# A change to a kernel

A Trainium2 kernel in Tile. Each change is traced through the code before it is run; then its result is given, and at the end why.

## The inputs

From the reference program:

~~~python
D_MODEL = 1024
BATCH = 1
SEQ = 256
DEPTH = 2
CHUNK = 64
Q_BLOCK = 128
HEAD_DIM = 64
N_BRANCHES = 4
BRANCH_WIDTH = 4 * HEAD_DIM
DIFF_HEADS = 4
DIFF_DH = HEAD_DIM // 2
CHUNK_HEADS = 4
BAND_PREV = 8
REL_CLIP = 128
MLA_HEADS = 4
MLA_Q_LORA = D_MODEL // 4
MLA_KV_LORA = D_MODEL // 8
MLA_NOPE = HEAD_DIM
MLA_ROPE = HEAD_DIM // 2
MLA_V = HEAD_DIM
ROPE_BASE = 10000.0
FOX_HEADS = 4
T5_BUCKETS = 32
T5_MAX_DIST = 128
N_GROUPS = 4
EXPERTS_PER_GROUP = 8
N_EXPERTS = N_GROUPS * EXPERTS_PER_GROUP
TOP_K = 2
D_EXPERT = D_MODEL // 2
MOE_BLOCK = 256
DEEPNORM_ALPHA = (2 * DEPTH) ** 0.25
DEEPNORM_BETA = (8 * DEPTH) ** -0.25
NORM_EPS = 1e-5
NEG_INF = -1e30
IN_SPLITS = (
    DIFF_HEADS * HEAD_DIM, DIFF_HEADS * HEAD_DIM, DIFF_HEADS * HEAD_DIM,
    CHUNK_HEADS * HEAD_DIM, CHUNK_HEADS * HEAD_DIM, CHUNK_HEADS * HEAD_DIM,
    MLA_Q_LORA, MLA_KV_LORA, MLA_ROPE,
    FOX_HEADS * HEAD_DIM, FOX_HEADS * HEAD_DIM, FOX_HEADS * HEAD_DIM, FOX_HEADS,
)
~~~

The reference program's inputs, by name, type and shape:

~~~text
x: float32 [1, 256, 1024]
ln_in_g: float32 [1024]
ln_in_b: float32 [1024]
t5_table: float32 [32, 4]
w_in: float32 [2, 1024, 2724]
b_forget: float32 [2, 4]
diff_lambda: float32 [2, 4, 32]
diff_norm_g: float32 [2, 64]
chunk_rel_bias: float32 [2, 257, 4]
mla_q_norm_g: float32 [2, 256]
mla_kv_norm_g: float32 [2, 128]
mla_w_uq: float32 [2, 256, 384]
mla_w_ukv: float32 [2, 128, 512]
w_gate: float32 [2, 4, 1024, 1024]
b_gate: float32 [2, 4, 1024]
w_branch: float32 [2, 4, 256, 1024]
w_out: float32 [2, 1024, 1024]
ln1_g: float32 [2, 1024]
ln1_b: float32 [2, 1024]
router_group_w: float32 [2, 1024, 4]
router_group_b: float32 [2, 4]
router_expert_w: float32 [2, 1024, 32]
router_expert_b: float32 [2, 32]
expert_w1: float32 [2, 32, 1024, 512]
expert_w3: float32 [2, 32, 1024, 512]
expert_w2: float32 [2, 32, 512, 1024]
ln2_g: float32 [2, 1024]
ln2_b: float32 [2, 1024]
~~~

## The kernel

This version passes the check below. Parts that the changes do not touch are left out, as marked.

~~~python
import math
import numpy as np
import concourse.bass as bass
import concourse.tile as tile
from concourse import mybir
from concourse.bass import ds
F32 = mybir.dt.float32
I32 = mybir.dt.int32
AF = mybir.ActivationFunctionType
OP = mybir.AluOpType
AX = mybir.AxisListType
L, S, D = 2, 256, 1024
DIN = 2724
NE, FE = 32, 512
C = 64
ALPHA = (2 * L) ** 0.25
EPS = 1e-5
NEG = -1e30
F32R = mybir.dt.float32r
RING, LATE, LATER = 4, 3, 3
STAGE, GT = 2, 2
ORDER = (2, 3, 0, 1)
T5_BUCKETS, T5_MAX = 32, 128
def t5_bucket(rel):
    nb = T5_BUCKETS // 2
    max_exact = nb // 2
    n = np.abs(rel)
    nf = np.maximum(n, 1).astype(np.float32)
    large = max_exact + (np.log(nf / np.float32(max_exact)) / np.float32(math.log(T5_MAX / max_exact))
                         * np.float32(nb - max_exact)).astype(np.int32)
    return np.where(rel > 0, nb, 0) + np.where(n < max_exact, n, np.minimum(large, nb - 1))
_C = {}
# ... lines 33 to 52 left out
def pack(parts):
    off = 0
    for k, a in parts.items():
        _C[k] = (off, a.shape[1])
        off += a.shape[1]
    return np.concatenate(list(parts.values()), 1)
def rsqrt(nc, pool, v, n):
    b = pool.tile([128, n], I32, name="rs_b")
    y = pool.tile([128, n], F32, name="rs_y")
    a = pool.tile([128, n], F32, name="rs_a")
    vh = pool.tile([128, n], F32, name="rs_v")
# ... lines 64 to 66 left out
    for _ in range(3):
        if n == 1:
            nc.vector.scalar_tensor_tensor(a, y, y, vh, op0=OP.mult, op1=OP.mult)
        else:
            nc.vector.tensor_tensor(a, y, y, op=OP.mult)
            nc.vector.tensor_tensor(a, a, vh, op=OP.mult)
        nc.vector.scalar_tensor_tensor(y, a, 1.5, y, op0=OP.add, op1=OP.mult)
    return y
class Ring:
    def __init__(self, jobs):
        self.jobs, self.tiles, self.home, self.slots, self.next = jobs, {}, {}, [], 0
    def add(self, pool, n, late=None):
        self.slots += [(pool, late)] * n
        self.fill()
    def remove(self, pool):
        self.slots = [s for s in self.slots if s[0] is not pool]
    def fill(self):
        while self.next < len(self.jobs):
            key, job = self.jobs[self.next]
            slot = next((s for s in self.slots if s[1] is None or key[:2] in [(s[1], w) for w in ("w1", "w3", "w2")]), None)
            if slot is None:
                return
            self.slots.remove(slot)
            self.home[key] = slot
            self.tiles[key] = slot[0].tile([128, 4096], F32, name="wslot")
            job(self.tiles[key])
            self.next += 1
    def __getitem__(self, key):
        return self.tiles[key]
    def free(self, *keys):
        for key in keys:
            del self.tiles[key]
            self.slots.append(self.home.pop(key))
        self.fill()
def program(tc, I, out):
# ... lines 102 to 104 left out
    PS = bass.MemoryType.PSUM
    const = ctx.enter_context(tc.tile_pool(name="const", bufs=1))
    ringp = ctx.enter_context(tc.tile_pool(name="ring", bufs=RING))
    small = ctx.enter_context(tc.tile_pool(name="small", bufs=2))
    def pool_(**kw):
        return tc.tile_pool(reuse_waits="tile", **kw)
    def bcast(src, n):
        return bass.AP(tensor=src.tensor, offset=src.offset, ap=[[0, 128], [1, n]])
    def load_gb(i, pool, tags, queue=nc.gpsimd, **kw):
        gb = []
        for j, tag in enumerate(tags):
            t = pool.tile([128, 2 * D // len(tags)], F32, name="gb", tag=tag, **kw)
            n = t.shape[1]
            queue.dma_start(t, bcast(I["lnrows"][i, n * j:n * j + n], n))
            gb += [t[:, c:c + 512] for c in range(0, n, 512)]
        return gb[:2], gb[2:]
    h = const.tile([128, 2, D], F32, name="h")
    nc.sync.dma_start(h[:, 0], I["x"][0:128])
    nc.scalar.dma_start(h[:, 1], I["x"][128:256])
    cp = const.tile([128, I["params"].shape[1]], F32, name="cp")
    first = sum(_C["ln0"])
    nc.gpsimd.dma_start(cp[:, :first], I["params"][:, :first])
    nc.scalar.dma_start(cp[:, first:], I["params"][:, first:])
    def K(name):
        o, n = _C[name]
        return cp[:, o:o + n]
    ident, uinc, ustr = K("ident"), K("uinc"), K("ustr")
    ones = const.tile([128, 128], F32, name="ones")
# ... lines 133 to 135 left out
    def cols(src, *ranges):
        def job(t):
            n = sum(b - a for a, b in ranges)
            tv = t[:, :8 * n].rearrange("p (k f) -> p k f", k=8)
            sv = src.rearrange("(p k) f -> p k f", k=8)
            o = 0
            for a, b in ranges:
                nc.sync.dma_start(tv[:, :, o:o + b - a], sv[:, :, a:b])
                o += b - a
        return job
    def rows_kp(src, a, b):
        def job(t):
            n = b - a
            nc.sync.dma_start(t[:, :8 * n].rearrange("p (k f) -> p k f", k=8),
                              src[:, a:b].rearrange("(k p) f -> p k f", p=128))
        return job
    def branches(l, n0, n1):
        def job(t):
            tv = t.rearrange("p (n k f) -> p n k f", n=2, k=2)
            for i, n in enumerate((n0, n1)):
                nc.sync.dma_start(tv[:, i], w_br[l, n].rearrange("(k p) f -> p k f", p=128))
        return job
    def flat(src, k):
        def job(t):
            nc.sync.dma_start(t, src.rearrange("(p k) f -> p (k f)", k=k))
        return job
    def pair_halves(ka, a, kb, b, axis):
        held = []
        def half(t, src, i):
            k = src.shape[0] // 128
            n = 4096 // k // 2
            s = (slice(None), slice(None), slice(n * i, n * i + n)) if axis else (slice(None), slice(k // 2 * i, k // 2 * i + k // 2))
            nc.sync.dma_start(t.rearrange("p (k f) -> p k f", k=k)[s], src.rearrange("(p k) f -> p k f", k=k)[s])
        def first(t):
            held.append(t)
            half(t, a, 0)
        def second(t):
            half(t, b, 0)
            half(held[0], a, 1)
            half(t, b, 1)
        return [(ka, first), (kb, second)]
    jobs = []
    for l in range(L):
        wi = w_in[l]
        def gates(n):
            return [((l, "g", n, a), cols(w_gate[l, n], (512 * a, 512 * a + 512))) for a in range(2)]
# ... lines 182 to 187 left out
        for i in range(NE // 2 + 1):
            if i < NE // 2:
                jobs += [((l, "w1", 2 * i), flat(w1[l, 2 * i], 8)), ((l, "w3", 2 * i), flat(w3[l, 2 * i], 8))]
            if i:
                e = 2 * i - 2
                if i < NE // 2:
                    jobs += [((l, "w2", e), flat(w2[l, e], 4)), ((l, "w2", e + 1), flat(w2[l, e + 1], 4))]
                else:
                    jobs += pair_halves((l, "w2", e), w2[l, e], (l, "w2", e + 1), w2[l, e + 1], 1)
            if i < NE // 2:
                e = 2 * i + 1
                if e < NE - 1:
                    jobs += [((l, "w1", e), flat(w1[l, e], 8)), ((l, "w3", e), flat(w3[l, e], 8))]
                else:
                    jobs += pair_halves((l, "w1", e), w1[l, e], (l, "w3", e), w3[l, e], 0)
    ring = Ring(jobs)
    ring.add(ringp, 1)
    def norm(t, src, st, act=False):
        mv = small.tile([128, 2], F32, name="ln_mv")
        nc.vector.bn_aggr(mv, st)
        v = small.tile([128, 1], F32, name="ln_v")
        nc.vector.tensor_scalar(v, mv[:, 1:2], EPS, None, op0=OP.add)
        y = rsqrt(nc, small, v, 1)
        nm = small.tile([128, 1], F32, name="ln_nm")
        nc.vector.scalar_tensor_tensor(nm, mv[:, 0:1], -1.0, y, op0=OP.mult, op1=OP.mult)
        nc.scalar.activation(h[:, t, 0:512], src[0], AF.Identity, bias=nm, scale=y)
        if act:
            nc.scalar.activation(h[:, t, 512:1024], src[1], AF.Identity, bias=nm, scale=y)
        else:
            nc.vector.tensor_scalar(h[:, t, 512:1024], src[1], mv[:, 0:1], y, op0=OP.subtract, op1=OP.mult)
    def halves(t):
        return [h[:, t, 512 * a:512 * a + 512] for a in range(2)]
    def affine(t, g, b, *engines):
        for a in range(2):
            s = slice(512 * a, 512 * a + 512)
            e = engines[a % len(engines)]
            e.tensor_tensor(h[:, t, s], h[:, t, s], g[a], op=OP.mult)
            e.tensor_tensor(h[:, t, s], h[:, t, s], b[a], op=OP.add)
    def turn(psum, k0, ts):
        hv = h.rearrange("t a (p k) -> t a k p", k=8)
        n = 4 // len(ts)
        ps = psum.tile([128, n, 128 * len(ts)], F32, name="tp")
        for i, t in enumerate(ts):
            for k in range(n):
                nc.tensor.transpose(ps[:, k, 128 * i:128 * i + 128], hv[:, t, k0 + k], ident)
        return ps
    def residual_ffn(acc, t):
        for a in range(2):
            nc.tensor.matmul(acc[t][a], K("alpha"), halves(t)[a], start=True, stop=False, skip_group_check=True)
    late_stack = [contextlib.ExitStack() for _ in range(L)]
    moe_small = ctx.enter_context(tc.tile_pool(name="moe_small", bufs=1))
    for t in range(2):
        st = small.tile([128, 2, 6], F32, name="ln_st")
        for a in range(2):
            nc.vector.bn_stats(st[:, a], halves(t)[a])
        norm(t, halves(t), st)
    def derive(l, dv):
        lam_init = 0.8 - 0.6 * math.exp(-0.3 * l)
        hbg = const.tile([128, 32], F32, name=f"hbg{l}")
        nc.vector.tensor_scalar(hbg, K(f"cols{l}")[:, 0:32], 0.5, None, op0=OP.mult)
        lp = small.tile([128, 2, 32], F32, name="lp")
        lr = dv[:, l, 0:128].rearrange("p (a b d) -> p a b d", a=2, b=2)
        nc.vector.tensor_tensor(lp, lr[:, :, 0], lr[:, :, 1], op=OP.mult)
        ls = small.tile([128, 2], F32, name="ls")
        nc.vector.tensor_reduce(ls, lp, axis=AX.X, op=OP.add)
        nc.scalar.activation(ls, ls, AF.Exp)
        nlam = const.tile([128, 1], F32, name=f"nlam{l}")
        nc.vector.scalar_tensor_tensor(nlam, ls[:, 1:2], -lam_init, ls[:, 0:1], op0=OP.add, op1=OP.subtract)
        dg = const.tile([128, 64], F32, name=f"dg{l}")
# ... lines 257 to 259 left out
    def mixing(l):
# ... lines 261 to 266 left out
        p1 = c3.enter_context(pool_(name=f"att{l}", bufs=1, side="right"))
        p2 = c3.enter_context(pool_(name=f"attb{l}", bufs=2, side="right"))
        c4 = c2.enter_context(contextlib.ExitStack())
        mm = c4.enter_context(pool_(name=f"mm{l}", bufs=3, space=PS))
# ... lines 271 to 275 left out
        uq = p1.tile([128, 2, 384], F32, name="uq")
        nc.sync.dma_start(uq, I["mla_w_uq"][l].rearrange("(k p) f -> p k f", p=128))
        ukv = p1.tile([128, 512], F32, name="ukv")
# ... lines 279 to 281 left out
        def rel_bias(g, queue):
            B = p1.tile([128, 4, 256], F32, name="rB")
            queue.dma_start(B, bass.AP(tensor=g.tensor, offset=g.offset, ap=[[1, 128], [384, 4], [1, 256]]))
            nc.gpsimd.memset(B[0:64, :, 0:64], NEG)
            return B
        tB = rel_bias(I["t5g"], nc.sync)
        if l == 0:
            dv = p1.tile([128, L, 192], F32, name="dv")
            nc.scalar.dma_start(dv, I["derive"])
        hThi = h8.tile([128, 8, 256], F32R, name="hThi", tag="h8")
        hTlo = h8.tile([128, 8, 256], F32R, name="hTlo", tag="h8")
        def w8(n, *key):
            return ring[(l, *key)][:, :8 * n].rearrange("p (k f) -> p k f", k=8)
        def split(w):
            w, room, engine = w if isinstance(w, tuple) else (w, None, nc.vector)
            a, b = w.shape[1:]
            big = a * b > 512
            hi, lo = [room[:, i].rearrange("p (a b) -> p a b", a=a) for i in range(2)] if room is not None else [stage.tile([128, 1024 if big else 512], F32R, name=name + "12"[big], bufs=STAGE if big else 1)
                      [:, :a * b].rearrange("p (a b) -> p a b", a=a) for name in ("hi", "lo")]
            nc.scalar.activation(hi, w, AF.Copy)
            engine.tensor_tensor(lo, w, hi.bitcast(F32), op=OP.subtract)
            return hi, lo
        class Stream:
            def __init__(self, *gens):
                def chain():
                    for g in gens:
                        yield from g
                self.gen = chain()
                self.parts = split(next(self.gen))
            def step(self, n=1):
                for _ in range(n):
                    if self.parts is not None:
                        try:
                            w = self.gen.send(self.parts)
                        except StopIteration:
                            self.parts = None
                            return
                        self.parts = split(w)
            def drain(self):
                while self.parts is not None:
                    self.step()
        def three(ps, st, mv, start, stop):
            nc.tensor.matmul(ps, st[0], mv[0], start=start, stop=False)
            nc.tensor.matmul(ps, st[0], mv[1], start=False, stop=False)
            nc.tensor.matmul(ps, st[1], mv[0], start=False, stop=stop)
        def lin_T(W, c0):
            ps = mm.tile([128, 2, 256], F32, name="mm")
            for j in range(2):
                hi, lo = yield W[:, :, c0 + 128 * j:c0 + 128 * j + 128]
                for k in range(8):
                    three(ps[:, j], (hi[:, k], lo[:, k]), (hThi[:, k], hTlo[:, k]), k == 0, k == 7)
            return ps
        def lin_N(W, n, engine=nc.vector):
            out = [mm.tile([128, 512], F32, name="mm") for _ in range(2)]
            for k0 in range(0, 8, 2):
                hi, lo = yield W[:, k0:k0 + 2, :n], None, nc.vector if k0 > 2 else engine
                for t in range(2):
                    ts = slice(128 * t, 128 * t + 128)
                    for k in range(2):
                        three(out[t][:, :n], (hThi[:, k0 + k, ts], hTlo[:, k0 + k, ts]), (hi[:, k], lo[:, k]),
                              k0 + k == 0, k0 + k == 7)
            return out
        def qk_T(W, scale, out):
            qk = p1.tile([128, 2, 2, 256], F32, name="qk", bufs=4)
            ps = yield from lin_T(W, 0)
            nc.scalar.activation(qk[:, 0], ps, AF.Copy, scale=scale)
            ps = yield from lin_T(W, 256)
            nc.vector.tensor_copy(qk[:, 1], ps)
            out += [qk[:, 0], qk[:, 1]]
        oTs = {}
        def attention(n, qk, bias, v, diff=False):
            if diff:
                halves = [((f, f + 2), [[(0, 2 * f), (2, 2 * f + 4)], [(1, 2 * f + 1), (3, 2 * f + 5)]]) for f in (0, 1)]
            else:
                halves = [((0, 1, 2, 3), [[(0, 0), (2, 2)], [(1, 1), (3, 3)]])]
            po = None
            kb = ((0, 0), (1, 0), (1, 1))
            for heads, banks in halves:
                P = p1.tile([128, 4, 384], F32, name="P", tag="s6", bufs=3)
                mx = small.tile([128, 2, 4], F32, name="mx")
                sm = small.tile([128, 2, 4], F32, name="sm")
                rs = small.tile([128, 2, 4], F32, name="rs")
                for t in range(2):
                    nk = 128 * (t + 1)
                    tiles = [lgp.tile([128, 2, nk], F32, name="lg") for _ in banks]
# ... lines 367 to 379 left out
                if diff:
                    c1 = small.tile([128, 2, 2], F32, name="c1")
                    nc.vector.tensor_scalar(c1, rs[:, :, 1:4:2], nlam, None, op0=OP.mult)
                    for hh in range(2):
                        for t in range(2):
                            sl = slice(0, 128) if t == 0 else slice(128, 384)
                            nc.vector.tensor_scalar(P[:, 2 * hh + 1, sl], P[:, 2 * hh + 1, sl], c1[:, t, hh:hh + 1],
                                                    None, op0=OP.mult)
# ... lines 388 to 391 left out
                if po is None:
                    po = op_.tile([128, 2, 4, 64], F32, name="po")
                nh = len(heads)
                for b, (t, kt) in enumerate(kb):
                    ps = tp.tile([128, 4, 128], F32, name="tp")
                    for hh in range(nh):
                        nc.tensor.transpose(ps[:, hh], P[:, 2 * hh if diff else hh, 128 * b:128 * b + 128], ident)
                    PT = p2.tile([128, 4, 128], F32, name="PT")
                    if b == 1:
                        nc.scalar.activation(PT[:, :nh], ps[:, :nh], AF.Copy)
                    else:
                        nc.vector.tensor_copy(PT[:, :nh], ps[:, :nh])
                    yield
# ... lines 405 to 407 left out
            o = p1.tile([128, 2, 4, 64], F32, name="o")
            if not diff:
                nc.vector.tensor_tensor(o, po, rs[:, :, :, None].to_broadcast([128, 2, 4, 64]), op=OP.mult)
            else:
                nc.scalar.activation(o, po, AF.Copy)
                sq = p1.tile([128, 2, 4, 64], F32, name="sq")
                nc.vector.tensor_tensor(sq, o, o, op=OP.mult)
                ss = small.tile([128, 8], F32, name="dss")
                nc.vector.tensor_reduce(ss, sq.rearrange("p a b d -> p (a b) d"), axis=AX.X, op=OP.add)
                v8 = small.tile([128, 8], F32, name="v8")
# ... lines 418 to 422 left out
            ps = tp.tile([128, 2, 2, 128], F32, name="tp")
# ... lines 424 to 427 left out
            hi = op0.tile([128, 2, 256], F32R, name="oThi")
            lo = op0.tile([128, 2, 256], F32R, name="oTlo")
# ... lines 430 to 434 left out
        def m_lin():
            mla["ps"] = yield from lin_N(w8(416, "m"), 416, nc.gpsimd if l else nc.vector)
        def m_norm():
            cab = p1.tile([128, 1600], F32, name="cab", tag="s6", bufs=3)
            ca = cab[:, 0:832].rearrange("p (t d) -> p t d", t=2)
            cqT = cab[:, 832:1600].rearrange("p (b t) -> p b t", b=3)
            ss = small.tile([128, 2, 2], F32, name="mss")
            junk = p1.tile([128, 256], F32, name="junk", tag="o")
# ... lines 443 to 449 left out
            v4 = small.tile([128, 4], F32, name="mv4")
# ... lines 451 to 457 left out
            for t in range(2):
                ps = tp.tile([128, 4, 128], F32, name="tp")
# ... lines 460 to 466 left out
        def f_lin():
            yield from qk_T(w8(512, "fqk"), 64 ** -0.5, fqk)
            ring.free((l, "fqk"))
            W = w8(260, "fv")
            fv = p1.tile([128, 2, 4, 64], F32, name="v", bufs=4)
            fx = small.tile([128, 2, 4], F32, name="fx")
            for t, ps in enumerate((yield from lin_N(W, 260))):
                nc.scalar.activation(fv[:, t].rearrange("p a d -> p (a d)"), ps[:, :256], AF.Copy)
                nc.vector.tensor_tensor(fx[:, t], ps[:, 256:260], rows[:, 0:4], op=OP.add)
            ring.free((l, "fv"))
            fox.update(v=fv, x=fx)
        def m_qkv():
            qkn = p1.tile([128, 2, 2, 4, 96], F32, name="qkn", tag="s6", bufs=3)
            q_n, k_n = qkn[:, 0], qkn[:, 1]
            mvv = p1.tile([128, 2, 4, 64], F32, name="v", bufs=4)
            rab = p1.tile([128, 2, 2, 4, 2, 16], F32, name="rab", tag="sq")
# ... lines 483 to 486 left out
            def rope(dst, src, t, nh, a, b):
                X = src.rearrange("p g (s d) -> p g s d", s=2)
                Y = dst.rearrange("p g (s d) -> p g s d", s=2)
                nc.vector.tensor_tensor(a, X, cs[:, t, None, None, :].to_broadcast([128, nh, 2, 16]), op=OP.mult)
                nc.vector.tensor_tensor(b, X, sn[:, t, None, None, :].to_broadcast([128, nh, 2, 16]), op=OP.mult)
                nc.vector.tensor_tensor(Y[:, :, 0], a[:, :, 0], b[:, :, 1], op=OP.subtract)
                nc.vector.tensor_tensor(Y[:, :, 1], b[:, :, 0], a[:, :, 1], op=OP.add)
            mqT = p1.tile([96, 4, 256], F32, name="mqT", tag="qk", bufs=4)
            mkT = p1.tile([96, 4, 256], F32, name="mkT", tag="qk", bufs=4)
            for t in range(2):
                ts = slice(128 * t, 128 * t + 128)
                ps = lgp.tile([128, 512], F32, name="lg")
# ... lines 499 to 502 left out
                ps = lgp.tile([128, 512], F32, name="lg")
# ... lines 504 to 507 left out
                kr = small.tile([128, 1, 32], F32, name="kr")
                a1 = small.tile([128, 1, 2, 16], F32, name="kra")
                b1 = small.tile([128, 1, 2, 16], F32, name="krb")
# ... lines 511 to 513 left out
            for t in range(2):
                ts = slice(128 * t, 128 * t + 128)
                for src, dst in ((q_n, mqT), (k_n, mkT)):
                    ps = tp.tile([128, 4, 128], F32, name="tp")
# ... lines 518 to 521 left out
            mB = p1.tile([128, 256], F32, name="mB")
# ... lines 523 to 528 left out
        def f_att():
            fx, fv = fox["x"], fox["v"]
            nl = small.tile([128, 8], F32, name="nl")
            na = small.tile([128, 8], F32, name="na")
# ... lines 533 to 539 left out
            nlb = p1.tile([128, 8, 128], F32, name="nlb", tag="s6", bufs=3)
            nc.vector.tensor_copy(nlb, nl[:, :, None].to_broadcast([128, 8, 128]))
            yield
            pcum = op_.tile([128, 2, 4], F32, name="po")
# ... lines 544 to 546 left out
            cum = small.tile([128, 2, 4], F32, name="cum")
            nc.vector.tensor_copy(cum, pcum)
            fB = p1.tile([128, 4, 384], F32, name="fB", tag="s6", bufs=3)
            for hh in range(4):
                ps = lgp.tile([128, 2, 128], F32, name="lg")
# ... lines 552 to 559 left out
                if hh % 2:
                    yield
            yield from attention(3, qk64(*fqk), lambda m, t: fB[:, m, 0:128] if t == 0 else fB[:, m, 128:384], fv)
        def qk64(q, k):
            def f(m, t, nk):
                b = 64 * (m % 2)
                return q[b:b + 64, m // 2, 128 * t:128 * t + 128], k[b:b + 64, m // 2, :nk]
            return f
        dqk, cqk, dcv = [], [], []
        def d_lin():
            yield from qk_T(w8(512, "dqk"), 32 ** -0.5, dqk)
            ring.free((l, "dqk"))
        def dc_lin():
            W = w8(512, "dcv")
            dcv.extend(p1.tile([128, 2, 4, 64], F32, name="v", bufs=4) for _ in range(2))
            for t, ps in enumerate((yield from lin_N(W, 512))):
                nc.scalar.activation(dcv[0][:, t].rearrange("p a d -> p (a d)"), ps[:, :256], AF.Copy)
                nc.vector.tensor_copy(dcv[1][:, t].rearrange("p a d -> p (a d)"), ps[:, 256:])
            ring.free((l, "dcv"))
            yield from qk_T(w8(512, "cqk"), 64 ** -0.5, cqk)
            ring.free((l, "cqk"))
        def qk32(m, t, nk):
            b = 32 * (m % 4)
            return dqk[0][b:b + 32, m // 4, 128 * t:128 * t + 128], dqk[1][b:b + 32, m // 4, :nk]
        def unit():
            return p0.tile([128, 2, 256], F32, name="mg", bufs=4)
        mg, parts = [], []
        def gate(n):
            i = ORDER.index(n)
            br = ring[(l, "br", i // 2)].rearrange("p (n k f) -> p n k f", n=2, k=2)
            for a in range(2):
                W = w8(512, "g", n, a)
                for j2 in range(2):
                    pg = yield from lin_T(W, 256 * j2)
                    gt = p0.tile([128, 2, 256], F32, name="gt", bufs=GT)
# ... lines 595 to 599 left out
                    pb = lgp.tile([128, 2, 256], F32, name="lg")
# ... lines 601 to 611 left out
                    else:
                        nc.vector.tensor_tensor(gt, mg[u], gt, op=OP.add)
                        if u < 3:
                            both = mgs.tile([128, 2, 2, 256], F32R, name="mgs", bufs=3)
                            mhi, mlo = both[:, 0], both[:, 1]
                        else:
                            mhi, mlo = [p0.tile([128, 2, 256], F32R, name="mgp", tag="mg", bufs=4) for _ in range(2)]
# ... lines 619 to 624 left out
        def weave(stream, steps, n=1):
            for _ in steps:
                stream.step(n)
        s = Stream(m_lin(), f_lin(), d_lin())
        ln = K(f"ln{2 * l}")
        for k0 in range(0, 8, 2):
            ps = turn(tp, k0, (0, 1))
            full = p2.tile([128, 2, 256], F32, name="full", tag="PT")
            for k in range(2):
                g, b = ln[:, k0 + k:k0 + k + 1], ln[:, 8 + k0 + k:9 + k0 + k]
                nc.scalar.activation(hThi[:, k0 + k], ps[:, k], AF.Identity, bias=b, scale=g)
                if k0 % 4:
                    nc.scalar.activation(full[:, k], ps[:, k], AF.Identity, bias=b, scale=g)
                else:
                    nc.vector.tensor_scalar(full[:, k], ps[:, k], g, b, op0=OP.mult, op1=OP.add)
            nc.vector.tensor_tensor(hTlo[:, k0:k0 + 2], full, hThi[:, k0:k0 + 2].bitcast(F32), op=OP.subtract)
        while "ps" not in mla:
            s.step()
        weave(s, m_norm())
        if l == 0:
            with tc.issue_after(mla["last"].ins):
                derived.extend(derive(i, dv) for i in range(L))
        hbg, nlam, dg = derived[l]
        weave(s, m_qkv())
        s.drain()
        s = Stream(dc_lin())
        weave(s, f_att())
        s.drain()
        s = Stream(gate(2))
        weave(s, attention(0, qk32, lambda m, t: tB[:, m // 2, back[t]], dcv[0], diff=True))
        s.drain()
        cB = rel_bias(I["crb"][l], nc.gpsimd)
        s = Stream(gate(3))
        weave(s, attention(1, qk64(*cqk), lambda m, t: cB[:, m, back[t]], dcv[1]))
        s.drain()
        c3.close()
        latep = late_stack[l].enter_context(pool_(name=f"late{l}", bufs=LATE, side="right"))
        mgs = c2.enter_context(pool_(name=f"mgs{l}", bufs=1, side="right"))
        ring.add(latep, LATE, l)
        gb = load_gb(2 * l, mgs, ("mgs", "mgs"), bufs=3)
        for t in range(2):
            affine(t, *gb, nc.gpsimd)
        sts = [small.tile([128, 2, 6], F32, name="ln_st") for _ in range(2)]
        def residual(t, a, ps):
            hs = h[:, t, 512 * a:512 * a + 512]
            nc.vector.scalar_tensor_tensor(hs, hs, ALPHA, ps, op0=OP.mult, op1=OP.add)
            nc.vector.bn_stats(sts[t][:, a], hs)
        def w_out_lin():
            gb1 = load_gb(1 + 2 * l, op0, ("oThi", "oTlo", "oThi", "oTlo"))
            rooms = [h8.tile([128, 2, D], F32R, name="room", tag="h8") for _ in range(2)]
            def part(ps, t, u, hi, lo):
                ts = slice(128 * t, 128 * t + 128)
                for k in range(2):
                    three(ps[t], [x[:, k, ts] for x in parts[u]], (hi[:, k], lo[:, k]), u + k == 0, u + k == 4)
            W = w8(512, "o", 0)
            ps = [mm.tile([128, 512], F32, name="mm") for _ in range(2)]
            for u in range(4):
                hi, lo = yield W[:, 2 * u:2 * u + 2]
                for t in range(2):
                    part(ps, t, u, hi, lo)
            for t in range(2):
                residual(t, 0, ps[t])
            W = w8(512, "o", 1)
            ps = [lgp.tile([128, 512], F32, name="lg") for _ in range(2)]
            wu = []
            for u in range(4):
                wu.append((yield W[:, 2 * u:2 * u + 2] if u < 2 else (W[:, 2 * u:2 * u + 2], rooms[u - 2], nc.vector)))
                part(ps, 0, u, *wu[-1])
            ring.free((l, "o", 0), (l, "o", 1))
            for t in range(2):
                if t:
                    for u in range(4):
                        part(ps, 1, u, *wu[u])
                residual(t, 1, ps[t])
                norm(t, halves(t), sts[t], t == 0)
            return gb1
        def tail():
            fin.append((yield from w_out_lin()))
        ln = K(f"ln{2 * l + 1}")
        rb = K(f"rb{l}")[0:40]
        ps = op_.tile([40, 1], F32, name="po")
        for k in range(8):
            nc.tensor.matmul(ps, rw[:, k], ln[:, 8 + k:9 + k], start=k == 0, stop=k == 7)
        nc.vector.tensor_tensor(rb, rb, ps, op=OP.add)
        nc.vector.tensor_tensor(rw, rw, ln[:, 0:8, None].to_broadcast([128, 8, 40]), op=OP.mult)
        fin = []
        Stream(gate(0), gate(1), tail()).drain()
        lg = moe_small.tile([128, 2, 40], F32, name="rlg")
        c4.close()
        moe = contextlib.ExitStack()
        accp = moe.enter_context(pool_(name=f"acc{l}", bufs=1, space=PS))
        acc = [[accp.tile([128, 512], F32, name=f"acc{t}{a}") for a in range(2)] for t in range(2)]
        order = c2.enter_context(contextlib.ExitStack())
        order.enter_context(tc.manual_schedule(engines={mybir.EngineType.PE}))
        for t in range(2):
            zT = h8.tile([128, 8, 128], F32, name="zT", tag="h8")
            pr = op_.tile([40, 128], F32, name="po")
            for k0, ps in [(k0, turn(tp, k0, (t,))) for k0 in (0, 4)]:
                if t and k0:
                    nc.vector.tensor_copy(zT[:, k0:k0 + 4], ps)
                else:
                    nc.scalar.activation(zT[:, k0:k0 + 4], ps, AF.Copy)
                for k in range(k0, k0 + 4):
                    nc.tensor.matmul(pr, rw[:, k], zT[:, k], start=k == 0, stop=k == 7)
            affine(t, *fin[0], nc.gpsimd)
            lT = h8.tile([40, 128], F32, name="lT", tag="h8")
            nc.scalar.activation(lT, pr, AF.Identity, bias=rb)
            ps = tp.tile([128, 40], F32, name="tp")
            nc.tensor.transpose(ps, lT, ident[0:40, 0:40])
            nc.vector.tensor_copy(lg[:, t], ps)
        residual_ffn(acc, 0)
        c2.close()
        laterp = late_stack[l].enter_context(pool_(name=f"later{l}", bufs=LATER, side="right"))
        ring.add(laterp, LATER, l)
        return lg, (latep, laterp), moe, acc
    def routing(lg, pool, psp):
        V = nc.vector
        U32 = mybir.dt.uint32
        pair = pool.tile([128, 2, 2, 32], F32, name="pair")
        OH = pool.tile([128, 2, 32], F32, name="OH")
        vals = []
        for t in range(2):
            gv = pool.tile([128, 8], F32, name=f"gv{t}")
            gi = pool.tile([128, 8], U32, name=f"gi{t}")
            V.max(gv, lg[:, t, 0:8])
            V.max_index(gi, gv, lg[:, t, 0:8])
            el = pool.tile([128, 32], F32, name=f"el{t}")
            V.tensor_tensor(el, K("group"), gi[:, 0:1].to_broadcast([128, 32]), op=OP.not_equal)
            V.scalar_tensor_tensor(el, el, NEG, lg[:, t, 8:40], op0=OP.mult, op1=OP.add)
            ev = pool.tile([128, 8], F32, name=f"ev{t}")
            ei = pool.tile([128, 8], U32, name=f"ei{t}")
            V.max(ev, el)
            V.max_index(ei, ev, el)
            V.tensor_tensor(pair[:, t], K("iota32")[:, None, :].to_broadcast([128, 2, 32]),
                            ei[:, 0:2, None].to_broadcast([128, 2, 32]), op=OP.is_equal)
            V.tensor_tensor(OH[:, t], pair[:, t, 0], pair[:, t, 1], op=OP.add)
            vals.append((gv, el, ev))
        pp = psp.tile([128, 2, 32], F32, name="px")
        nc.tensor.matmul(pp[:, 0], ustr, OH[:, 0], start=True, stop=True)
        nc.tensor.matmul(pp[:, 1], ones, OH[:, 0], start=True, stop=False)
        nc.tensor.matmul(pp[:, 1], ustr, OH[:, 1], start=False, stop=True)
        pos = pool.tile([128, 2, 32], F32, name="pos")
        V.scalar_tensor_tensor(pos, pp, 1.0, OH, op0=OP.add, op1=OP.mult)
        return pos, OH, pair, vals
    def gates_of(lg, pair, vals, pool):
        V = nc.vector
        G = pool.tile([128, 2, 32], F32, name="G")
        for t, (gv, el, ev) in enumerate(vals):
            neg = pool.tile([128, 2], F32, name="neg")
            V.tensor_scalar(neg[:, 0:1], gv[:, 0:1], -1.0, None, op0=OP.mult)
            V.tensor_scalar(neg[:, 1:2], ev[:, 0:1], -1.0, None, op0=OP.mult)
            ex = pool.tile([128, 32], F32, name="ex")
            sm = pool.tile([128, 2], F32, name="gsm")
            nc.scalar.activation(ex[:, 0:4], lg[:, t, 0:4], AF.Exp, bias=neg[:, 0:1], accum_out=sm[:, 0:1])
            nc.scalar.activation(ex, el, AF.Exp, bias=neg[:, 1:2], accum_out=sm[:, 1:2])
            e2 = pool.tile([128, 2], F32, name="e2")
            nc.scalar.activation(e2, ev[:, 0:2], AF.Exp, bias=neg[:, 1:2])
            V.reciprocal(sm, sm)
            V.tensor_scalar(e2, e2, sm[:, 1:2], None, op0=OP.mult)
            den = pool.tile([128, 1], F32, name="den")
            V.tensor_tensor(den, e2[:, 0:1], e2[:, 1:2], op=OP.add)
            V.reciprocal(den, den)
            V.tensor_scalar(e2, e2, sm[:, 0:1], den, op0=OP.mult, op1=OP.mult)
            V.tensor_scalar(G[:, t], pair[:, t, 0], e2[:, 0:1], None, op0=OP.mult)
            V.scalar_tensor_tensor(G[:, t], pair[:, t, 1], e2[:, 1:2], G[:, t], op0=OP.mult, op1=OP.add)
        return G
    def overflow_list(OH, pool, psp):
        V = nc.vector
        nb = S // C - 1
        T = psp.tile([128, 2, 32], F32, name="T")
        for t in range(2):
            nc.tensor.matmul(T[:32, 0, 0:1], OH[:, t], ones[:, 0:1], start=t == 0, stop=t == 1)
        act = pool.tile([32, nb], F32, name="act")
        cnt = pool.tile([32, 2], F32, name="cnt")
        yield
        V.tensor_copy(cnt[:, 0:1], T[:32, 0, 0:1])
        V.tensor_scalar(act, K("over")[0:32], cnt[:, 0:1], None, op0=OP.is_lt)
        sel = pool.tile([32, 3, nb, 8], F32, name="sel")
        lin = pool.tile([32, 24], F32, name="lin")
        V.tensor_reduce(cnt[:, 1:2], act, axis=AX.X, op=OP.add)
        nc.tensor.matmul(T[:32, 1, 0:1], ustr[0:32, 0:32], cnt[:, 1:2], start=True, stop=True)
        yield
        rk = pool.tile([32, nb], F32, name="rk")
        V.tensor_scalar(rk, K("iota1")[0:32, 0:nb], T[:32, 1, 0:1], None, op0=OP.add)
        V.tensor_tensor(sel[:, 0], K("iota1")[0:32, None, 0:8].to_broadcast([32, nb, 8]),
                        rk[:, :, None].to_broadcast([32, nb, 8]), op=OP.is_equal)
        V.tensor_tensor(sel[:, 2], sel[:, 0], act[:, :, None].to_broadcast([32, nb, 8]), op=OP.mult)
        V.tensor_scalar(sel[:, 0], sel[:, 2], K("iota32c")[0:32], None, op0=OP.mult)
        V.tensor_tensor(sel[:, 1], sel[:, 2], K("over")[0:32, :, None].to_broadcast([32, nb, 8]), op=OP.mult)
        V.tensor_reduce(lin[:, 0:16].rearrange("p (a i) -> p a i", a=2), sel[:, 0:2].rearrange("p a b i -> p a i b"),
                        axis=AX.X, op=OP.add)
        V.tensor_copy(lin[:, 16:17], cnt[:, 1:2])
        pl = psp.tile([128, 32], F32, name="T")
        nc.tensor.matmul(pl[:, 0:17], ones[0:32], lin[:, 0:17], start=True, stop=True)
        lst = pool.tile([128, 17], I32, name="lst")
        V.tensor_copy(lst, pl[:, 0:17])
        before = pool.tile([128, 8], F32, name="before")
        V.tensor_copy(before, pl[:, 8:16])
        yield lst, before
    def experts(l, lg, late, c2, acc):
        p1 = c2.enter_context(pool_(name=f"moe{l}", bufs=1))
        p2 = c2.enter_context(pool_(name=f"moeb{l}", bufs=2))
        wkp = c2.enter_context(pool_(name=f"wk{l}", bufs=1, space=PS, side="right"))
        p1.tile([128, D], F32, name="ys")
        hk = h.rearrange("t a (p k) -> t a k p", k=8)
        def start_up():
            nonlocal pos, OH, G
            pos, OH, pair, vals = routing(lg, p1, wkp)
            st[0] = dict(Dm=placed(0))
            first = overflow_list(OH, p1, wkp)
            next(first)
            residual_ffn(acc, 1)
            next(first)
            gathers = gather(0)
            next(gathers)
            first = next(first)
            next(gathers)
            G = gates_of(lg, pair, vals, p1)
            hidden(0, 0, first)
        pos = OH = G = None
        def act_pair(hps, psT, gT, fill=(None, None)):
            hs = p1.tile([128, 4, 128], F32, name="hs")
            nc.scalar.activation(hs, hps.rearrange("q (p j) -> q j p", j=4), AF.Copy)
            if fill[0]:
                fill[0]()
            ps = psT.tile([128, 4, 128], F32, name="T")
            for j in range(4):
                nc.tensor.transpose(ps[:, j], hs[:, j], ident)
            if fill[1]:
                fill[1]()
            th = p1.tile([128, 4, C], F32, name="th")
            nc.scalar.activation(th, ps[:, :, 0:C], AF.Tanh, scale=0.5)
            nc.vector.scalar_tensor_tensor(th, th, 1.0, ps[:, :, 0:C], op0=OP.add, op1=OP.mult)
            nc.vector.scalar_tensor_tensor(gT, th, 0.5, ps[:, :, C:2 * C], op0=OP.mult, op1=OP.mult)
        def overflow(lst, before):
            n_over = nc.values_load(lst[0:1, 16:17], min_val=0, max_val=8)
            with tc.For_i(0, n_over, 1) as i:
                ev = nc.values_load(lst[0:1, ds(i, 1)], engines=[mybir.EngineType.SP, mybir.EngineType.DVE],
                                    min_val=0, max_val=NE - 1)
                pe = p1.tile([128, 2], F32, name="ope")
                ge = p1.tile([128, 2], F32, name="oge")
                nc.vector.tensor_scalar(pe, pos[:, :, ds(ev, 1)].rearrange("p a b -> p (a b)"), before[:, ds(i, 1)], None,
                                        op0=OP.subtract)
                nc.vector.tensor_copy(ge, G[:, :, ds(ev, 1)].rearrange("p a b -> p (a b)"))
                Dm = p2.tile([128, 2, C], F32, name="Dm")
                Dg = p1.tile([128, 2, C], F32, name="Dg")
                for t in range(2):
                    nc.vector.tensor_scalar(Dm[:, t], io, pe[:, t:t + 1], None, op0=OP.is_equal)
                    nc.vector.tensor_scalar(Dg[:, t], Dm[:, t], ge[:, t:t + 1], None, op0=OP.mult)
                px = wkp.tile([128, 8, C], F32, name="px")
                for k in range(8):
                    for t in range(2):
                        nc.tensor.matmul(px[:, k], hk[:, t, k], Dm[:, t], start=t == 0, stop=t == 1)
                xg = p2.tile([128, 8, C], F32, name="xg")
                nc.vector.tensor_copy(xg, px)
                ph = wkp.tile([128, FE], F32, name="py")
                for k in range(8):
                    wt = p1.tile([128, 2, FE], F32, name="ys")
                    for s, src in enumerate((w1, w3)):
                        nc.sync.dma_start(wt[:, s], src[l, ds(ev, 1)].rearrange("o (p k) f -> (o p) k f", k=8)[:, k])
                    for s in range(2):
                        nc.tensor.matmul(ph[C * s:C * s + C], xg[:, k], wt[:, s], start=k == 0, stop=k == 7)
                gT = p2.tile([128, 4, C], F32, name="gT0")
                act_pair(ph, wkp, gT)
                pd = wkp.tile([C, 2, 128], F32, name="T")
                for t in range(2):
                    nc.tensor.transpose(pd[:, t], Dg[:, t], ident)
                DgT = p2.tile([C, 2, 128], F32, name="DgT")
                nc.vector.tensor_copy(DgT, pd)
                py = [wkp.tile([C, 512], F32, name=nm) for nm in ("py", "px")]
                for j in range(4):
                    wt = p1.tile([128, D], F32, name="ys")
                    nc.sync.dma_start(wt, w2[l, ds(ev, 1)].rearrange("o (p k) f -> (o p) k f", k=4)[:, j])
                    for a in range(2):
                        nc.tensor.matmul(py[a], gT[:, j], wt[:, 512 * a:512 * a + 512], start=j == 0, stop=j == 3)
                ys = p1.tile([C, D], F32, name="ys")
                for a in range(2):
                    nc.vector.tensor_copy(ys[:, 512 * a:512 * a + 512], py[a])
                for t in range(2):
                    for a in range(2):
                        nc.tensor.matmul(acc[t][a], DgT[:, t], ys[:, 512 * a:512 * a + 512], start=False, stop=False,
                                         skip_group_check=True)
        st = {}
        io = K("iota1")
        def placed(i):
            Dm = p2.tile([128, 2, 2, C], F32, name="Dm")
            pv = pos[:, :, 2 * i:2 * i + 2, None].to_broadcast([128, 2, 2, C])
            nc.vector.tensor_tensor(Dm, io[:, None, None, :].to_broadcast([128, 2, 2, C]), pv, op=OP.is_equal)
            return Dm
        def gather(i):
            Dm = st[i]["Dm"]
            xg = st[i]["xg"] = p2.tile([128, 8, 2 * C], F32, name="xg")
            for k0 in (0, 4):
                px = wkp.tile([128, 4, 2 * C], F32, name="py" if i == 0 and k0 else "px")
                for k in range(4):
                    for t in range(2):
                        nc.tensor.matmul(px[:, k], hk[:, t, k0 + k], Dm[:, t].rearrange("p e s -> p (e s)"),
                                         start=t == 0, stop=t == 1)
                nc.vector.tensor_copy(xg[:, k0:k0 + 4], px)
                yield
        def scatter(i):
            Dg = p1.tile([128, 2, 2, C], F32, name="Dg")
            gv = G[:, :, 2 * i:2 * i + 2, None].to_broadcast([128, 2, 2, C])
            nc.vector.tensor_tensor(Dg, st[i]["Dm"], gv, op=OP.mult)
            pd = wkp.tile([128, 2, 128], F32, name="T")
            for t in range(2):
                nc.tensor.transpose(pd[:, t], Dg[:, t].rearrange("p e s -> p (e s)"), ident)
            DgT = p2.tile([128, 2, 128], F32, name="DgT")
            nc.vector.tensor_copy(DgT, pd)
            st[i]["DgT"] = DgT
        def hidden(i, e, first=None, fill=(None, None)):
            xg = st[i]["xg"]
            ph = wkp.tile([128, FE], F32, name="ph")
            W = [ring[(l, w, 2 * i + e)].rearrange("p (k f) -> p k f", k=8) for w in ("w1", "w3")]
            for k in range(8):
                for s in range(2):
                    nc.tensor.matmul(ph[C * s:C * s + C], xg[:, k, C * e:C * e + C], W[s][:, k],
                                     start=k == 0, stop=k == 7)
            if first:
                overflow(*first)
            ring.free((l, "w1", 2 * i + e), (l, "w3", 2 * i + e))
            gT = p2.tile([128, 4, C], F32, name=f"gT{e}")
            act_pair(ph, wkp, gT, fill)
            st[i]["gT", e] = gT
        def y_part(i, a):
            if a == 0:
                st[i]["ys"] = p1.tile([128, D], F32, name="ys")
            W = [ring[(l, "w2", 2 * i + e)].rearrange("p (j d) -> p j d", j=4) for e in range(2)]
            py = wkp.tile([128, 512], F32, name="px" if a else "py")
            for j in range(4):
                for e in range(2):
                    nc.tensor.matmul(py[C * e:C * e + C], st[i]["gT", e][:, j],
                                     W[e][:, j, 512 * a:512 * a + 512], start=j == 0, stop=j == 3)
            nc.scalar.activation(st[i]["ys"][:, 512 * a:512 * a + 512], py, AF.Copy)
            if a:
                ring.free((l, "w2", 2 * i), (l, "w2", 2 * i + 1))
        def combine(i, *parts):
            for t, a in parts:
                nc.tensor.matmul(acc[t][a], st[i]["DgT"][:, t], st[i]["ys"][:, 512 * a:512 * a + 512],
                                 start=False, stop=i == n - 1, skip_group_check=True)
                if i == n - 1:
                    nc.vector.bn_stats(sts[t][:, a], acc[t][a])
        every = [(t, a) for t in range(2) for a in range(2)]
        sts = [small.tile([128, 2, 6], F32, name="ln_st") for _ in range(2)]
        n = NE // 2
        with tc.manual_schedule(engines={mybir.EngineType.PE}):
            start_up()
        for i in range(n):
            if i:
                hidden(i, 0)
                for a in range(2):
                    y_part(i - 1, a)
            else:
                scatter(i)
            if i == n - 1:
                break
            hidden(i, 1)
            st[i + 1] = dict(Dm=placed(i + 1))
            for _ in gather(i + 1):
                pass
            scatter(i + 1)
            if i:
                combine(i - 1, *every)
        with tc.manual_schedule(engines={mybir.EngineType.PE}):
            hidden(n - 1, 1, fill=(lambda: combine(n - 2, every[0]), lambda: combine(n - 2, *every[1:3])))
            y_part(n - 1, 0)
            combine(n - 2, every[3])
            y_part(n - 1, 1)
            combine(n - 1, *every)
        for pool in late:
            ring.remove(pool)
        late_stack[l].close()
        if l == L - 1:
            gb = load_gb(2 + 2 * l, p2, ("xg", "xg"), queue=nc.sync)
        for t in range(2):
            norm(t, acc[t], sts[t])
        if l == L - 1:
            for t in range(2):
                affine(t, *gb, nc.vector, nc.gpsimd)
                for a in range(2):
                    s = slice(512 * a, 512 * a + 512)
                    (nc.scalar if a else nc.sync).dma_start(out[128 * t:128 * t + 128, s], h[:, t, s])
        c2.close()
    for l in range(L):
        experts(l, *mixing(l))
    ctx.close()
def layout(inputs):
    A = {k: np.asarray(v) for k, v in inputs.items()}
    r = 127 - np.arange(384)
    d = {"x": A["x"].reshape(S, D)}
    ln = [(A["ln_in_g"], A["ln_in_b"])]
    for l in range(L):
        ln += [(A["ln1_g"][l], A["ln1_b"][l]), (A["ln2_g"][l], A["ln2_b"][l])]
    d["lnrows"] = np.stack([np.concatenate(p) for p in ln])
    d["t5g"] = A["t5_table"][t5_bucket(r)].T
    d["crb"] = A["chunk_rel_bias"][:, np.clip(r, -128, 128) + 128].transpose(0, 2, 1)
    parts = consts()
    parts = {"ident": parts["ident"], "ln0": np.concatenate([v.reshape(128, 8) for v in ln[0]], 1), **parts}
    for l in range(L):
        rb = [A["router_group_b"][l], np.full(4, NEG, np.float32), A["router_expert_b"][l], np.zeros(88, np.float32)]
        parts[f"rb{l}"] = np.concatenate(rb)[:, None]
        parts[f"rows{l}"] = np.broadcast_to(A["b_forget"][l], (128, 4))
        parts[f"cols{l}"] = np.concatenate([A["b_gate"][l].reshape(32, 128).T, A["mla_q_norm_g"][l].reshape(2, 128).T,
                                            A["mla_kv_norm_g"][l][:, None]], 1)
        rw = np.concatenate([A["router_group_w"][l], np.zeros((D, 4), np.float32), A["router_expert_w"][l]], 1)
        parts[f"rw{l}"] = rw.reshape(128, 8 * 40)
    for i, p in enumerate(ln[1:], 1):
        parts[f"ln{i}"] = np.concatenate([v.reshape(128, 8) for v in p], 1)
    d["params"] = pack(parts)
    d["derive"] = np.broadcast_to(np.concatenate([A["diff_lambda"].reshape(L, 128), A["diff_norm_g"]], 1)[None], (128, L, 192))
    for n in ("w_in", "mla_w_uq", "mla_w_ukv", "w_gate", "w_branch", "w_out", "expert_w1", "expert_w3", "expert_w2"):
        d[n] = A[n]
    return {k: np.ascontiguousarray(v) for k, v in d.items()}
def kernel(**inputs):
    import concourse.bacc as bacc
    from concourse.bass_utils import run_bass_kernel_spmd
    arrays = {f"in_{k}_dram": v for k, v in layout(inputs).items()}
    nc = bacc.Bacc("TRN2", target_bir_lowering=False, num_devices=1)
    I = {k[3:-5]: nc.dram_tensor(k, v.shape, mybir.dt.from_np(v.dtype), kind="ExternalInput").ap()
         for k, v in arrays.items()}
    out = nc.dram_tensor("out_0_dram", (S, D), F32, kind="ExternalOutput").ap()
    with tile.TileContext(nc) as tc:
        program(tc, I, out)
    r = run_bass_kernel_spmd(nc, [arrays], core_ids=[0])
    return r.results[0]["out_0_dram"].reshape(1, S, D)
~~~

## The check

Each version is built for the chip and then run in the instruction-level simulator with its race detector on. The run must end, and the outputs must be finite and agree with the reference within bounds. A version can fail by a data race, a semaphore race, a deadlock, NaN or inf, wrong values, a read of memory that it has not written, or a refusal by the build. The simulator fills memory that was never written with NaN and refuses most reads of bytes that still belong to an earlier tile. Tile gives a tile its slot at its first write; tiles of one tag take their slots in the order in which the code first writes them, while other ready work may be reordered; a deadlock over slots is found when the kernel is built.

## Change 1, to the kernel above

~~~diff
--- before.py
+++ after.py
@@ -840,7 +840,8 @@
             first = next(first)
             next(gathers)
             G = gates_of(lg, pair, vals, p1)
-            hidden(0, 0, first)
+            hidden(0, 0)
+            st['first'] = first
         pos = OH = G = None
         def act_pair(hps, psT, gT, fill=(None, None)):
             hs = p1.tile([128, 4, 128], F32, name="hs")
@@ -971,7 +972,7 @@
             start_up()
         for i in range(n):
             if i:
-                hidden(i, 0)
+                hidden(i, 0, st['first'] if i == 4 else None)
                 for a in range(2):
                     y_part(i - 1, a)
             else:
~~~

### Trace

1. The diff, hunk by hunk.
 - `start_up`: `hidden(0, 0, first)` becomes `hidden(0, 0)`, and the pair `(lst, before)` is kept as `st['first']`. The overflow loop no longer follows the first `ph` matmuls. Tiles involved: `lst`, `before` (p1, one slot each).
 - Main loop: `hidden(i, 0, st['first'] if i == 4 else None)`. The loop is now traced after the `ph` matmuls of pair 4. It writes tags Dm, xg, gT0, DgT (p2, 2 slots), ope, oge, Dg, ys, hs, th (p1, 1 slot), PSUM px, py, T (wkp, 1 slot), and accumulates into `acc`.

2. Names and lifetimes of the moved reads. `first = next(first)` makes the pair before `st['first'] = first`. The key is a string and the others are integers, so no entry collides. `lst` and `before` are written only in `overflow_list`, and no other tile takes those tags. `pos` and `G` are set by `nonlocal` in `start_up`, which is complete before i = 4. `h` is not written until the final norm. All bytes read have a writer.

3. Does the later point upset the sums? The overflow matmuls into `acc` use `start=False, stop=False`, as `combine` does, after `residual_ffn` wrote both t with `start=True`. The last stop is at i = 15. The Trainium skill's PSUM page says a matmul without `first_mm` adds where the bit is set, so the place in the sequence changes only rounding order. Closed.

4. PSUM slots at i = 4. `ph` of pair 4 is live across the loop, and the overflow uses `py`, `px` and `T` instead. `px` of `gather(4)` was copied by `tensor_copy(xg[:, k0:k0 + 4], px)`, `py` of `y_part(2, 0)` by the activation into ys, `T` of `scatter(4)` into DgT. All three can be released without anything past the loop. Closed.

5. p2 slots, walked by hand. Trip i = 3 traces hidden(3,0), y_part(2), hidden(3,1), placed(4), gather(4), scatter(4), combine(2). Then trip 4 begins with hidden(4,0).
 - Dm: Dm3 and Dm4 have had their last reads in scatter(3) and scatter(4). Free.
 - xg: xg4 is still needed by hidden(4,1); xg3 finished in hidden(3,1). One slot free.
 - gT0: gT0 of pair 3 is needed by y_part(3); pair 2's is finished. One free.
 - ys: ys2 ends with combine(2). Free.

6. DgT: is one of its two slots free? `scatter(3)` wrote DgT3 in trip 2, and its reader is `combine(3)`, traced at the end of trip 4. `scatter(4)` wrote DgT4 in trip 3, and its reader is `combine(4)`, in trip 5. Both slots are therefore owned at hidden(4,0), with both readers traced after the loop. The overflow body then does `DgT = p2.tile([C, 2, 128], F32, name="DgT")` and `nc.vector.tensor_copy(DgT, pd)`, which needs a third.

7. Is this ordinary tightness in the passing code? At trip 1, `scatter(2)` is traced before `combine(0)`, also a third DgT. There `combine(0)` needs only DgT0 and ys0, both ready, and the DVE copy can wait for it. That wait resolves because nothing in combine(0) depends on DgT2.

8. Can `combine(3)` run ahead of the overflow copy in the same way? It reads ys3, written by y_part(3), traced after the loop. The overflow body first writes its own tiles of tag `ys` (the `wt` and `ys` tiles), so ys3 must get its single slot after them. The last overflow `ys` is written from `py`, whose matmuls share the body with the DgT copy, and its readers are the matmuls with `DgT[:, t]`. So overflow DgT waits for combine(3), combine(3) for ys3, ys3 for the overflow `ys` release, and that for overflow DgT. A cycle. The loop is also a control-flow body, and work traced after it does not enter it. The body is traced whatever `n_over` is at run time.

9. Why the old place closed: at hidden(0,0) no DgT existed, since `scatter(0)` comes after `start_up`. Both slots were empty.

10. Weights: `ring.free` follows the loop, and the body loads its own through `ys` on sync. No further fault is needed there.

11. Weighing: numbers, names and PSUM close. The DgT slots do not, and the cycle holds on every schedule and is independent of data. The forecast is a slot deadlock found while the kernel is built.

Verdict before the run: it deadlocks (chance of passing: 4 in 100).

### Result

The version deadlocked.

~~~text
DeadlockException: Deadlock detected!
Tile DgT_3748 (needed by I-3640, BassTileLoopBlock from kernel.py::862) is waiting for a slot of tag 'DgT' (without tag= or offset=, a tile's tag is its name) of pool 'moeb0' (bufs=2); all of that tag's slots are held by DgT_3478, DgT_3603.
Tile ph_3816 (needed by I-3817, InstMatmult from kernel.py::942) is waiting for a slot of tag 'ph' (without tag= or offset=, a tile's tag is its name) of pool 'wk0' (bufs=1); all of that tag's slots are held by ph_3609.
Tile wslot_3812 (needed by I-3813, InstDMACopy from kernel.py::160) is waiting for a slot of tag 'wslot' (without tag= or offset=, a tile's tag is its name) of pool 'ring' (bufs=4); all of that tag's slots are held by wslot_3434, wslot_3436, wslot_3501, wslot_3777.
Tile wslot_3835 (needed by I-3836, InstDMACopy from kernel.py::160) is waiting for a slot of tag 'wslot' (without tag= or offset=, a tile's tag is its name) of pool 'later0' (bufs=3); all of that tag's slots are held by wslot_3503, wslot_3538, wslot_3540.
Tile wslot_3937 (needed by I-3938, InstDMACopy from kernel.py::160) is waiting for a slot of tag 'wslot' (without tag= or offset=, a tile's tag is its name) of pool 'late0' (bufs=3); all of that tag's slots are held by wslot_3559, wslot_3561, wslot_3775.
If the tiles on a line above must be live at the same time, raise bufs= for their tag or give some of them another tag.
  line 1047, in kernel: with tile.TileContext(nc) as tc:
~~~

## Trying a fix

Steps 6 and 8 found it: DgT_3748, needed by loop block I-3640, waits in moeb0 (bufs=2) behind DgT_3478 and DgT_3603, those of pairs 3 and 4. The overflow DgT needs a slot without later readers; p1's Dg slot, done after the transposes, is one.

~~~diff
--- before.py
+++ after.py
@@ -891,5 +891,5 @@
                 for t in range(2):
                     nc.tensor.transpose(pd[:, t], Dg[:, t], ident)
-                DgT = p2.tile([C, 2, 128], F32, name="DgT")
+                DgT = p1.tile([C, 2, 128], F32, name="DgT", tag="Dg")
                 nc.vector.tensor_copy(DgT, pd)
                 py = [wkp.tile([C, 512], F32, name=nm) for nm in ("py", "px")]
~~~

The overflow DgT now follows the body's Dg in one slot: both transposes finish reading Dg before the copy out of pd. Each needs 1024 bytes per partition, so no space is added. Xg and gT0 each keep one free slot at the loop, and ys, hs, th, px, py and T are released before it. The remaining risk is the loop outside the manual PE schedule, or a fault beyond it that the deadlock hid; neither shows in the code. Chance of passing: 85 in 100.

The patched version passed the check.

The run confirms that the version builds with the loop at pair 4 and its `DgT` in the `Dg` slot, and that the outputs agree; how many times the loop's body ran is not printed. It was not run on a chip. The patch cures the fault for the check and keeps the move. "Each needs 1024 bytes" is false: the body's `Dg` needs 512; `scatter`'s `Dg` makes the slot 1024. A tag of its own in `p1` would also give the body's `DgT` a free slot, if the added space fits.

## Why change 1 failed

The rule that decides the case comes from the check's slot rule and the message: a tile waits until a slot of its tag is released, and the loop is held as one block over that wait. Before the change the loop ran in `hidden(0, 0)`, before `scatter(0)`, so both `DgT` slots were empty. At the new place both are held for `combine(3)` and `combine(4)`, which need `ys` tiles whose turn in the single `ys` slot comes after the loop's own. The waits on `ph` and `wslot` most likely follow from the stuck loop.

On a chip. The build stops while the instructions are being ordered, so no program exists and nothing reaches a chip.

The trace in hindsight. Steps 6 and 8 decided it, and they hold. The shared `acc` is a further tie from `combine(3)` to the loop, left unsaid in step 8.

The first result names no `Dm`, `xg`, `gT0`, `px`, `py` or `T` wait, in line with steps 4 and 5. The patched version bears this out: with only the slot of the body's `DgT` changed, the build ends and the values agree, as step 3 expected. No step rested on left-out lines.

To carry over. When a block that allocates tiles is moved, count for each shared tag the tiles already live at the new place whose last readers are written after it. If they fill the slots of the tag, check whether those readers can run without the block.
